# A change to a kernel

A Trainium2 kernel in Tile. Each change is traced through the code before it is run; then its result is given, and at the end why.

## The inputs

From the reference program:

~~~python
D_MODEL = 1024
BATCH = 1
SEQ = 1024
DEPTH = 1
GM_WIDTH = D_MODEL
GM_GROUPS = 8
GM_GROUP_DIM = GM_WIDTH // GM_GROUPS
GM_CHUNK = 128
SSM_D_INNER = 2 * D_MODEL
SSM_HEAD_DIM = 64
SSM_HEADS = SSM_D_INNER // SSM_HEAD_DIM
SSM_GROUPS = 8
SSM_HEADS_PER_GROUP = SSM_HEADS // SSM_GROUPS
SSM_STATE = 128
SSM_CONV = 4
SSM_CHUNK = 128
SSM_CONV_DIM = SSM_D_INNER + 2 * SSM_GROUPS * SSM_STATE
N_BRANCH = 2
SPLITS = (
    GM_WIDTH,
    2 * GM_WIDTH,
    3 * GM_WIDTH,
    3 * GM_WIDTH + SSM_D_INNER,
    3 * GM_WIDTH + SSM_D_INNER + SSM_CONV_DIM,
    3 * GM_WIDTH + SSM_D_INNER + SSM_CONV_DIM + SSM_HEADS,
    3 * GM_WIDTH + SSM_D_INNER + SSM_CONV_DIM + SSM_HEADS + D_MODEL,
)
N_IN = 3 * GM_WIDTH + SSM_D_INNER + SSM_CONV_DIM + SSM_HEADS + N_BRANCH * D_MODEL
EPS = 1e-6
kernel_name = "hybrid_gmlp_ssd_gated_merge"
_drawn_inputs = setup_inputs
def setup_inputs(seed: int = 0) -> dict:
    key = jax.random.key(seed)
    ks = jax.random.split(key, 24)
    nrm = jax.random.normal
    L, D = DEPTH, D_MODEL
    dt0 = jnp.exp(jax.random.uniform(ks[10], (L, SSM_HEADS), minval=np.log(1e-3), maxval=np.log(1e-1)))
    return {
        "x": nrm(ks[0], (BATCH, SEQ, D), jnp.float32),
        "c": nrm(ks[1], (BATCH, D), jnp.float32),
        "ada_w": nrm(ks[2], (L, D, 3 * D), jnp.float32) * D ** -0.5,
        "ada_b": 0.01 * nrm(ks[3], (L, 3 * D), jnp.float32),
        "norm_w": 1.0 + 0.1 * nrm(ks[4], (L, D), jnp.float32),
        "w_in": nrm(ks[5], (L, D, N_IN), jnp.float32) * D ** -0.5,
        "gm_ln_w": 1.0 + 0.1 * nrm(ks[6], (L, GM_WIDTH), jnp.float32),
        "gm_ln_b": 0.01 * nrm(ks[7], (L, GM_WIDTH), jnp.float32),
        "gm_ws": nrm(ks[8], (L, GM_GROUPS, GM_CHUNK, GM_CHUNK), jnp.float32) * GM_CHUNK ** -0.5,
        "gm_bs": 1.0 + 0.1 * nrm(ks[9], (L, GM_GROUPS, GM_CHUNK), jnp.float32),
        "conv_w": nrm(ks[11], (L, SSM_CONV, SSM_CONV_DIM), jnp.float32) * SSM_CONV ** -0.5,
        "conv_b": 0.01 * nrm(ks[12], (L, SSM_CONV_DIM), jnp.float32),
        "dt_bias": dt0 + jnp.log(-jnp.expm1(-dt0)),
        "a_log": jnp.log(jax.random.uniform(ks[13], (L, SSM_HEADS), minval=1.0, maxval=16.0)),
        "d_skip": 1.0 + 0.1 * nrm(ks[14], (L, SSM_HEADS), jnp.float32),
        "ssm_norm_w": 1.0 + 0.1 * nrm(ks[15], (L, SSM_D_INNER), jnp.float32),
        "w_proj_a": nrm(ks[16], (L, GM_WIDTH, D), jnp.float32) * GM_WIDTH ** -0.5,
        "w_proj_b": nrm(ks[17], (L, SSM_D_INNER, D), jnp.float32) * SSM_D_INNER ** -0.5,
        "w_out": nrm(ks[18], (L, D, D), jnp.float32) * D ** -0.5,
        "final_norm_w": 1.0 + 0.1 * nrm(ks[19], (D,), jnp.float32),
    }
def setup_inputs(seed=0):
    import zlib
    import numpy as np
    out = dict(_drawn_inputs(seed))
    spreads = {}
    factors = {'ada_b': 5.493,
     'gm_ln_w': 3.422,
     'gm_ln_b': 39.527,
     'conv_b': 24.003,
     'd_skip': 20.294,
     'gm_bs': 2.72}
    for name, (base, spread) in spreads.items():
        noise = np.random.default_rng([zlib.crc32(name.encode()), seed]).standard_normal(out[name].shape)
        drawn = base * np.exp(spread * noise) if base else spread * noise
        out[name] = __import__('jax').numpy.asarray(drawn.astype(out[name].dtype))
    for name, factor in factors.items():
        out[name] = (out[name] * factor).astype(out[name].dtype)
    return out
~~~

## The kernel

This version passes the check below. Parts that the changes do not touch are left out, as marked.

~~~python
from contextlib import ExitStack
import concourse.bass as bass
import concourse.tile as tile
from concourse import mybir
from concourse._compat import with_exitstack
from concourse.masks import make_identity
F32 = mybir.dt.float32
F32R = mybir.dt.float32r
I32 = mybir.dt.int32
AF = mybir.ActivationFunctionType
ALU = mybir.AluOpType
PSUM = bass.MemoryType.PSUM
DRAM = bass.MemoryType.DRAM
P = 128
D = 1024
S = 1024
KT = D // P
NCH = S // P
NG = 8
HPG = 4
NH = 32
HD = 64
EPS = 1e-6
COL_U, COL_V, COL_ZG = 0, 1024, 2048
COL_Z = 3072
COL_XBC = 5120
COL_DT = 9216
COL_GA, COL_GB = 9248, 10272
@with_exitstack
def hybrid_kernel(
    ctx: ExitStack,
    tc: tile.TileContext,
    x, c, ada_w, ada_b, norm_w, w_in, gm_ln_w, gm_ln_b, gm_ws, gm_bs, conv_w, conv_b,
    dt_bias, a_log, d_skip, ssm_norm_w, w_proj_a, w_proj_b, w_out, final_norm_w,
    out,
):
    nc = tc.nc
    V, A, G, PE = nc.vector, nc.scalar, nc.gpsimd, nc.tensor
    ctx.enter_context(nc.allow_non_contiguous_dma(reason="small parameter vectors"))
    x, out = x[0], out[0]
    ada_w, w_in, gm_ws, gm_bs = ada_w[0], w_in[0], gm_ws[0], gm_bs[0]
    w_proj_a, w_proj_b, w_out = w_proj_a[0], w_proj_b[0], w_out[0]
    dram = ctx.enter_context(tc.tile_pool(name="dram", bufs=1, space=DRAM))
    def dt_(shape, name):
        return dram.tile(shape, F32, name=name, tag=name)
    acs_d = dt_([NG, 4, HPG, 256], "acs_d")
    rs_d = [dt_([1, S], f"rs_d{g}") for g in range(NG)]
    v_d = dt_([NG, P, NCH * P], "v_d")
    ya_d = [dt_([P, S], f"ya_d{g}") for g in range(NG)]
    mt_d = [dt_([P, S], f"mt_d{g}") for g in range(NG)]
    yb_d = [dt_([P, S], f"yb_d{n}") for n in range(2 * NG)]
    wo_d = [dt_([P, D], f"wo_d{k}") for k in range(KT)]
    th_d = dt_([2 * D, S], "th_d")
    s_d = [dt_([P, 4, 6, 256], f"s_d{g}") for g in range(NG)]
    const = ctx.enter_context(tc.tile_pool(name="const", bufs=1))
    def cst(shape, name, dt=F32):
        return const.tile(shape, dt, name=name, tag=name)
    pin = tc.keep_in_program_order
    def mm(acc, l, r, first=True, last=True):
        pin(PE.matmul(acc, l, r, start=first, stop=last))
    def tp(dst, src, idn):
        pin(PE.transpose(dst, src, idn))
    def f32(t):
        return t.bitcast(F32)
    def load(dst, src):
        pin(nc.sync.dma_start(dst, src))
    def store(dst, src):
        nc.scalar.dma_start(dst, src)
    ident = cst([P, P], "ident")
    make_identity(nc, ident)
    ones = cst([P, P], "ones")
    G.memset(ones, 1.0)
    tri = cst([P, P], "tri")
    G.affine_select(out=tri, in_=ones, compare_op=ALU.is_ge, fill=0.0, base=0,
                    pattern=[[1, P]], channel_multiplier=-1)
    nhalf = cst([P, NCH], "nhalf")
    V.memset(nhalf, -0.5)
    def rsqrt(dst, v, tmp):
        V.tensor_scalar(dst.bitcast(I32), v.bitcast(I32), -0.5, float(0x5F3759DF),
                        op0=ALU.mult, op1=ALU.add)
        for _ in range(3):
            V.tensor_mul(tmp, dst, dst)
            V.scalar_tensor_tensor(tmp, tmp, -0.5, v, op0=ALU.mult, op1=ALU.mult)
            V.scalar_tensor_tensor(dst, tmp, 1.5, dst, op0=ALU.add, op1=ALU.mult)
    par = cst([P, P], "par")
    par2 = cst([P, P], "par2")
    cwt = cst([P, P], "cwt")
    dtb = cst([P, NH], "dtb")
    abc = cst([P, NH], "abc")
    dskt = cst([P, 16], "dskt")
    dsk = cst([P, NH], "dsk")
    sc = cst([P, KT], "sc")
    dthq = cst([P, NCH * NH], "dthq")
    dde = cst([P, NCH * NH], "dde")
    nacs = cst([P, NCH * NH], "nacs")
    cd = cst([P, NCH * NH], "cd")
    ssq = cst([P, NG * NCH], "ssq")
    conv_wt = cwt.rearrange("p (k i) -> p k i", k=4)
    conv_bt = par2[:, 0:32]
    snw = par2[:, 32:48]
    lnw = par2[:, 48:56]
    lnb = par2[:, 56:64]
    hpool = tc.tile_pool(name="hpool", bufs=1, reuse_waits="tile")
    hp = hpool.__enter__()
    BN = ("b11", "t2", "t3", "t1", "t4", "b21", "b22")
    bop = {}
    for nm in BN:
        bop[nm] = [[hp.tile([P, 512], F32R, name=f"{nm}{v}{k}", tag=f"{nm}{v}{k}") for k in range(4)] for v in "hl"]
    KS = (0, 4, 1, 5, 2, 6, 3, 7)
    W0 = 288
    NB0 = 3
    ps0 = tc.tile_pool(name="ps0", bufs=1, space=PSUM)
    psum0 = ps0.__enter__()
    def ax(name, tag="pm"):
        return psum0.tile([P, 512], F32, name=name, tag=tag, bufs=1)
    with tc.tile_pool(name="p0", bufs=1, reuse_waits="tile") as p0:
        pxs = {(0, 0): ax("px0_0", "px")}
        pp = ax("pp")
        accw = [psum0.tile([P, 1024], F32, name=f"acc{i}", tag=f"acc{i}") for i in range(NB0)]
        accs = [[t[:, 0:512], t[:, 512:1024]] for t in accw]
        xt = [p0.tile([P, D], F32, name=f"x{t}", tag=f"x{t}") for t in range(NCH)]
        aw, wk = {}, {}
        pms, mds, hhs = {}, {}, {}
        def aw_tile(n):
            return p0.tile([P, KT, 2, P], F32, name=f"aw{n}", tag="aw", bufs=2)
        def hf_tile(k, h):
            return p0.tile([P, 512], F32, name=f"hf{k}_{h}", tag="hf", bufs=8)
        aw[0] = aw_tile(0)
        hfs = {(0, 0): hf_tile(0, 0)}
        pk = p0.tile([P, P], F32, name="pk", tag="pk")
        V.memset(pk, 0.0)
        scz = p0.tile([P, KT, 32], F32, name="scz", tag="scz")
        V.memset(scz, 0.0)
        pkb = p0.tile([P, 2, P], F32, name="pkb", tag="pkb")
        V.memset(pkb[:, 0], 0.0)
        at = 0
        for src, n in [(c, 8), (norm_w, 8), (ada_b, 24)]:
            load(pk[at : at + n, :], src[0].rearrange("(r q) -> r q", q=P))
            at += n
        def load_aw(n):
            k = KS[n]
            if n:
                aw[n] = aw_tile(n)
            for j in range(2):
                load(aw[n][:, :, j, :],
                     ada_w[:, j * D + k * P : j * D + (k + 1) * P].rearrange("(k p) c -> p k c", p=P))
        def load_w0(n):
            k = KS[n]
            raw = p0.tile([P, W0], F32, name=f"w0r{n}", tag="w0r", bufs=2)
            hi = p0.tile([P, W0], F32R, name=f"w0h{n}", tag="w0h", bufs=2)
            lo = p0.tile([P, W0], F32R, name=f"w0l{n}", tag="w0l", bufs=2)
            load(raw, w_in[k * P : (k + 1) * P, COL_DT : COL_DT + W0])
            wk[n] = (raw, hi, lo)
        def split_w0(n):
            raw, hi, lo = wk[n]
            pin(A.copy(hi, raw))
            pin(V.tensor_sub(lo, raw, f32(hi)))
        def load_x(ts):
            for t in ts:
                load(xt[t], x[t * P : (t + 1) * P, :])
        load_x(range(4))
        load_aw(0)
        load_w0(0)
        load_x(range(4, NCH))
        load_aw(1)
        load_w0(1)
        at = 0
        for src, n in [(conv_b, 32), (ssm_norm_w, 16), (gm_ln_w, 8), (gm_ln_b, 8)]:
            load(pkb[at : at + n, 0], src[0].rearrange("(r q) -> r q", q=P))
            at += n
        load(pkb[:, 1], conv_w[0].rearrange("k (i q) -> (k i) q", q=P))
        tp(pp[:, 0:P], pk, ident)
        pin(V.tensor_copy(par, pp[:, 0:P]))
        pin(V.tensor_scalar_add(par[:, 24:32], par[:, 24:32], 1.0))
        pin(A.activation(sc, par[:, 0:8], AF.Tanh, scale=0.5))
        pin(V.scalar_tensor_tensor(sc, sc, 1.0, par[:, 0:8], op0=ALU.add, op1=ALU.mult))
        pin(V.tensor_scalar_mul(sc, sc, 0.5))
        pin(V.tensor_copy(scz[:, :, 0:1], sc.unsqueeze(2)))
        def matvec(n):
            pms[n] = pm = ax(f"pm{n}")
            for i in range(KT):
                q = i % 4
                mm(pm[32 * q : 32 * q + 32, 0:256], scz[:, i, :], aw[n][:, i].rearrange("p j c -> p (j c)"),
                   i < 4, i >= 4)
            row = p0.tile([P, 256], F32, name=f"row{n}", tag="row", bufs=2)
            pin(V.tensor_copy(row, pm[:, 0:256]) if n == 0 else A.copy(row, pm[:, 0:256]))
            mds[n] = row
        def modulation(n):
            k, pm, row = KS[n], pms[n], mds[n]
            for j in range(2):
                mm(pm[:, 256 + j : 257 + j], row[:, j * P : (j + 1) * P], ones[:, 0:1])
            md = p0.tile([P, 2], F32, name=f"md{n}", tag="md", bufs=3)
            pin(V.tensor_add(md[:, 0:1], pm[:, 256:257], par[:, 16 + k : 17 + k]))
            pin(V.scalar_tensor_tensor(md[:, 1:2], pm[:, 257:258], par[:, 24 + k : 25 + k], par[:, 8 + k : 9 + k],
                                       op0=ALU.add, op1=ALU.mult))
            mds[n] = md
        def transposes(n, h):
            k = KS[n]
            px = pxs[n, h] if n + h == 0 else ax(f"px{n}_{h}", "px")
            for i in range(4):
                tp(px[:, i * P : (i + 1) * P], xt[4 * h + i][:, k * P : (k + 1) * P], ident)
            pxs[n, h] = px
        def rows_of_h(n, h):
            k, md, px = KS[n], mds[n], pxs[n, h]
            if k < 4 and h:
                hh = p0.tile([P, 512], F32R, name=f"b12h{k}", tag="b12h", bufs=2)
                hl = p0.tile([P, 512], F32R, name=f"b12l{k}", tag="b12l", bufs=2)
            else:
                nm = ("b11" if k < 4 else ("b21", "b22")[h])
                hh, hl = bop[nm][0][k % 4], bop[nm][1][k % 4]
            if n + h:
                hfs[k, h] = hf_tile(k, h)
            hf = hfs[k, h]
            if n + h:
                pin(A.activation(hf, px, AF.Identity, scale=md[:, 1:2], bias=md[:, 0:1]))
            else:
                pin(V.tensor_scalar(hf, px, md[:, 1:2], md[:, 0:1], op0=ALU.mult, op1=ALU.add))
            pin(V.tensor_copy(hh, hf))
            pin(V.tensor_sub(hl, hf, f32(hh)))
            hhs[n, h] = (hh, hl)
        def t_split(nm, k, t, eng):
            hi, lo = bop[nm][0][k], bop[nm][1][k]
            pin(A.copy(hi, t))
            pin(eng.tensor_sub(lo, t, f32(hi)))
        def t_first(k):
            b11, b12 = hfs[k, 0], hfs[k, 1]
            pin(V.tensor_sub(b11, b12, b11))
            t_split("t1", k, b11, G if k == 3 else V)
        def t_second(k):
            b11, b12, b22 = hfs[k, 0], hfs[k, 1], hfs[k + 4, 1]
            pin(V.tensor_sub(b12, b22, b12))
            pin(V.tensor_sub(b22, b22, b11))
        def t_third(k):
            b21, b22 = hfs[k + 4, 0], hfs[k + 4, 1]
            pin(V.tensor_sub(b21, b21, b22))
            t_split("t2", k, b22, V)
        def t_parts(k):
            t_split("t3", k, hfs[k, 1], G if k == 3 else V)
            t_split("t4", k, hfs[k + 4, 0], V)
        def first_products(n):
            raw, wh, wl = wk[n]
            for h in halves(n):
                hh, hl = hhs[n, h]
                for lw, r in ((wh, hh), (wl, hh), (wh, hl)):
                    for i, c0 in enumerate((0, 32, 160)):
                        mm(accs[i][h], lw[:, c0 : c0 + P], r, n == 0 and lw is wh and r is hh,
                           n == KT - 1 and r is hl)
                        yield
        def halves(n):
            return (0, 1) if KS[n] < 4 else (1, 0)
        sq0 = p0.tile([P, NCH], F32, name="sq0", tag="sq0")
        rs = p0.tile([P, NCH], F32, name="rs", tag="rs")
        junk = p0.tile([P, D], F32, name="junk", tag="junk")
        def square(t):
            pin(A.activation(junk, xt[t], AF.Square, accum_out=sq0[:, t : t + 1]))
        def factors(b):
            bs = slice(4 * b, 4 * b + 4)
            pin(V.tensor_scalar(sq0[:, bs], sq0[:, bs], 1.0 / D, EPS, op0=ALU.mult, op1=ALU.add))
            pin(G.tensor_tensor(rs[:, bs], sq0[:, bs], nhalf[:, bs], op=ALU.pow))
        def normed(t, half, eng):
            part = xt[t][:, half * 512 : (half + 1) * 512]
            if eng is A:
                pin(A.mul(part, part, rs[:, t : t + 1]))
            else:
                pin(V.tensor_scalar_mul(part, part, rs[:, t : t + 1]))
        for t in range(4):
            square(t)
        factors(0)
        for t in range(4):
            normed(t, 0, V)
        transposes(0, 0)
        split_w0(0)
        for t in range(4):
            normed(t, 1, V)
        matvec(0)
        modulation(0)
        rows_of_h(0, 0)
        for t in range(4, NCH):
            square(t)
        factors(1)
        for half in range(2):
            for t in range(4, NCH):
                normed(t, half, A if t > 5 else V)
        split_w0(1)
        def prepare(n):
            if n == 1:
                return {
                    9: lambda: (transposes(0, 1), matvec(1), rows_of_h(0, 1)),
                    12: lambda: (transposes(1, 1), modulation(1), rows_of_h(1, 1)),
                    16: lambda: (transposes(1, 0), rows_of_h(1, 0)),
                }
            a, b = halves(n)
            return {
                1: lambda: matvec(n),
                3: lambda: transposes(n, a),
                5: lambda: (modulation(n), rows_of_h(n, a)),
                11: lambda: (transposes(n, b), rows_of_h(n, b)),
            }
        def small_parameters():
            pp = ax("pp1")
            for i in range(2):
                tp(pp[:, i * P : (i + 1) * P], pkb[:, i], ident)
            for i in range(2):
                pin(V.tensor_copy((par2, cwt)[i], pp[:, i * P : (i + 1) * P]))
            pin(V.tensor_scalar_mul(snw, snw, 0.5))
            for hh in range(2):
                part = slice(hh * HD, (hh + 1) * HD)
                pin(V.tensor_scalar_mul(dskt[part, :], dsk.rearrange("p (i h) -> p i h", h=2)[part, :, hh], 0.5))
        for n in range(KT):
            k = KS[n]
            todo = prepare(n + 1) if n + 1 < KT else {}
            for at, _ in enumerate(first_products(n), 1):
                if at == 1 and n + 2 < KT:
                    load_aw(n + 2)
                    load_w0(n + 2)
                if at == 1 and n == 1:
                    load(dtb, dt_bias.to_broadcast([P, NH]))
                    load(abc, a_log.to_broadcast([P, NH]))
                    load(dsk, d_skip.to_broadcast([P, NH]))
                if at == (2 if n == KT - 1 else 7) and k >= 4:
                    t_third(k - 4)
                if at == (2 if n == KT - 1 else 13) and k >= 4:
                    t_parts(k - 4)
                if at == 7 and n and k < 4:
                    t_first(k)
                if at in todo:
                    todo[at]()
                if at == 17 and n == 0:
                    t_first(k)
                if k < 4 and at == (18 if n == 0 else 9 if n == KT - 2 else 13):
                    t_second(k)
                if at == 2 and 0 < n < KT - 1:
                    split_w0(n + 1)
                if n == 4 and at == 8:
                    small_parameters()
    wpool = tc.tile_pool(name="wpool", bufs=1, reuse_waits="tile")
    wp = wpool.__enter__()
    wspool = tc.tile_pool(name="wspool", bufs=1, reuse_waits="tile")
    wsp = wspool.__enter__()
    w4pool = tc.tile_pool(name="w4pool", bufs=1, side="right", reuse_waits="tile")
    w4p = w4pool.__enter__()
    gmpool = tc.tile_pool(name="gmpool", bufs=1, side="right", reuse_waits="tile")
    gm = gmpool.__enter__()
    w4 = [w4p, 6]
    def wide(name, dt=F32):
        return w4[0].tile([P, S], dt, name=name, tag="w4", bufs=w4[1])
    dtt = gm.tile([P, S], F32, name="dtt", tag="dtt")
    def first_blocks():
        for h in range(2):
            V.tensor_copy(dtt[0:NH, h * 512 : (h + 1) * 512], accs[0][h][0:NH, :])
        for i in (1, 2):
            sg = wide(f"sg{i}")
            for h in range(2):
                pin(A.activation(sg[:, h * 512 : (h + 1) * 512], accs[i][h], AF.Tanh, scale=0.5))
            store(th_d[(i - 1) * P : i * P, :], sg)
    def bank(name):
        return psum.tile([P, 512], F32, name=name, tag="bk", bufs=8)
    tasks = []
    slot = [0]
    def later(delay, f, *a):
        tasks.append((slot[0] + delay, f, a))
    def run_tasks():
        slot[0] += 1
        due = [t for t in tasks if t[0] <= slot[0]]
        for t in due:
            tasks.remove(t)
            t[1](*t[2])
    def wt(name, tag, bufs, dt=F32R):
        return (wsp if tag == "ws" else wp).tile([P, 512], dt, name=name, tag=tag, bufs=bufs)
    def split(name, t, keep):
        hi, lo = wt(f"{name}h", "wh", 8), wt(f"{name}l", "wl", 8)
        keep(A.copy(hi, t))
        keep(V.tensor_sub(lo, t, f32(hi)))
        return hi, lo
    def pair_weights(name, c1, c2, pinned=False):
        a = {}
        for nm, col, k0 in (("11", c1, 0), ("21", c2, 0), ("22", c2, 4), ("12", c1, 4)):
            a[nm] = t = wt(f"a{nm}{name}", "ws", 8, F32)
            load(t.rearrange("p (k c) -> p k c", k=4),
                 w_in[k0 * P : (k0 + 4) * P, col : col + P].rearrange("(k p) c -> p k c", p=P))
        s1, s2, s4 = (wt(f"s{i}{name}", "ws", 8, F32) for i in (1, 2, 4))
        s3 = a["21"]
        keep = pin if pinned else lambda i: i
        G.tensor_add(s1, s3, a["22"])
        G.tensor_sub(s2, s1, a["11"])
        G.tensor_sub(s3, a["11"], s3)
        G.tensor_sub(s4, a["12"], s2)
        ops = {}
        for nm, t in (("p1", a["11"]), ("p6", s2), ("p7", s3), ("p5", s1), ("p4", a["22"]), ("p2", a["12"]),
                      ("p3", s4)):
            ops[nm] = split(f"{nm}{name}", t, keep)
            if pinned and nm == "p1":
                first_blocks()
                keep = lambda i: i
        return ops
    def product(ps, l, bn, first=True):
        (lh, ll), (rh, rl) = l, bop[bn]
        for n, (lw, r) in enumerate(((lh, rh), (lh, rl), (ll, rh))):
            for k in range(4):
                pin(PE.matmul(ps, lw[:, k * P : (k + 1) * P], r[k], start=first and n + k == 0,
                              stop=n == 2 and k == 3, skip_group_check=not first))
        run_tasks()
    def pair(name, ops, done2, done1, after=lambda n: None):
        pa, pb, pe, pc, pd = (bank(f"{n}{name}") for n in "abecd")
        product(pa, ops["p1"], "b11")
        c1 = wide(f"c1{name}")
        u2 = c1[:, 512:1024]
        with tc.high_priority():
            A.copy(u2, pa)
        after(0)
        product(pb, ops["p6"], "t2")
        with tc.high_priority():
            V.tensor_add(u2, u2, pb)
        after(1)
        c2 = wide(f"c2{name}")
        product(pe, ops["p7"], "t3")
        u3 = c2[:, 0:512]
        with tc.high_priority():
            V.tensor_add(u3, u2, pe)
        after(2)
        product(pc, ops["p5"], "t1")
        with tc.high_priority():
            V.tensor_add(c2[:, 512:1024], u3, pc)
        after(3)
        product(pd, ops["p4"], "t4")
        with tc.high_priority():
            V.tensor_add(u3, u3, pd)
        after(4)
        done2(c2)
        product(pa, ops["p2"], "b21", False)
        with tc.high_priority():
            A.copy(c1[:, 0:512], pa)
        product(pc, ops["p3"], "b22", False)
        with tc.high_priority():
            V.tensor_add(u2, u2, pc)
        done1(c1)
    wst = gm.tile([P, NG, P], F32, name="wst", tag="wst")
    bsb = gm.tile([P, D], F32, name="bsb", tag="bsb")
    bst = gm.tile([P, NCH, NG, 6], F32, name="bst", tag="bst")
    mv = gm.tile([P, NCH, 2], F32, name="mv", tag="mv")
    vr = gm.tile([P, 3, NCH], F32, name="vr", tag="vr")
    def dt_part1():
        n = NCH * NH
        v3 = lambda t: t.rearrange("p (a b) -> p a b", a=NCH)
        bc = lambda t: t.unsqueeze(1).to_broadcast([P, NCH, NH])
        sm1 = wide("sm1").rearrange("p (a n) -> p a n", a=4)
        sm2 = wide("sm2").rearrange("p (a n) -> p a n", a=4)
        e, q, pl, dtr = (sm1[:, i] for i in range(4))
        dth, adt = sm2[:, 0], sm2[:, 1]
        pt = bank("pdtt")
        for ch in range(NCH):
            tp(pt[:, ch * NH : (ch + 1) * NH], dtt[0:NH, ch * P : (ch + 1) * P], ident[0:NH, 0:NH])
        V.tensor_tensor(v3(dtr), v3(pt[:, 0:n]), bc(dtb), op=ALU.add)
        V.scalar_tensor_tensor(e, dtr, -1.0, dtr, op0=ALU.mult, op1=ALU.max)
        A.activation(e, e, AF.Exp, scale=-1.0)
        later(2, dt_part1b, e, q, pl, dtr, dth, adt)
    def dt_part1b(e, q, pl, dtr, dth, adt):
        V.tensor_scalar_add(q, e, 2.0)
        V.reciprocal(q, q)
        V.tensor_mul(e, e, q)
        V.tensor_mul(q, e, e)
        V.tensor_scalar_mul(pl, q, 1.0 / 19)
        later(2, dt_part1c, e, q, pl, dtr, dth, adt, (17, 15, 13, 11))
    def dt_part1c(e, q, pl, dtr, dth, adt, ms):
        for m in ms:
            V.scalar_tensor_tensor(pl, pl, 1.0 / m, q, op0=ALU.add, op1=ALU.mult)
        if ms[-1] == 11:
            later(2, dt_part1c, e, q, pl, dtr, dth, adt, (9, 7, 5, 3))
        else:
            later(2, dt_part1d, e, pl, dtr, dth, adt)
    def dt_part1d(e, pl, dtr, dth, adt):
        v3 = lambda t: t.rearrange("p (a b) -> p a b", a=NCH)
        bc = lambda t: t.unsqueeze(1).to_broadcast([P, NCH, NH])
        V.scalar_tensor_tensor(pl, pl, 1.0, e, op0=ALU.add, op1=ALU.mult)
        V.tensor_scalar(dtr, dtr, 0.0, 0.5, op0=ALU.max, op1=ALU.mult)
        V.tensor_add(dth, dtr, pl)
        pin(A.activation(abc, abc, AF.Exp))
        pin(V.tensor_scalar_mul(abc, abc, -2.0))
        V.tensor_mul(v3(adt), v3(dth), bc(abc))
        V.tensor_scalar_mul(dthq, dth, 0.25)
        later(4, dt_part2, dth, adt)
    def dt_part2(dth, adt):
        n = NCH * NH
        pa = bank("pacs")
        mm(pa[:, 0:n], tri, adt)
        mm(pa[:, n : 2 * n], ones, adt)
        V.tensor_scalar_mul(nacs, pa[:, 0:n], -1.0)
        A.activation(cd, pa[:, n : 2 * n], AF.Exp)
        V.tensor_add(dde, pa[:, n : 2 * n], nacs)
        A.activation(dde, dde, AF.Exp)
        V.tensor_mul(dde, dde, dthq)
        later(3, dt_part3)
    def dt_part3():
        act = wide("act")[0:NH, :]
        for q in range(2):
            pt = bank(f"pact{q}")
            for i in range(4):
                ch = q * 4 + i
                tp(pt[0:NH, i * P : (i + 1) * P], nacs[:, ch * NH : (ch + 1) * NH], ident)
            V.tensor_scalar_mul(act[:, q * 512 : (q + 1) * 512], pt[0:NH, :], -1.0)
        for g in range(NG):
            store(acs_d[g].rearrange("s h t -> h s t"),
                  act[HPG * g : HPG * (g + 1), :].rearrange("h (s t) -> h s t", s=4))
    def mix_weights():
        load(bsb, gm_bs.rearrange("g t -> (g t)").unsqueeze(0).to_broadcast([P, D]))
        wsn = wide("wsn").rearrange("p (g s) -> p g s", g=NG)
        load(wsn, gm_ws.rearrange("g t s -> t g s"))
        G.affine_select(out=wsn, in_=wsn, compare_op=ALU.is_ge, fill=0.0, base=0,
                        pattern=[[0, NG], [-1, P]], channel_multiplier=1)
        later(4, mix_weights2, wsn)
    def mix_weights2(wsn):
        for q in range(2):
            pw = bank(f"pw{q}")
            for i in range(4):
                tp(pw[:, i * P : (i + 1) * P], wsn[:, q * 4 + i, :], ident)
            V.tensor_copy(wst[:, q * 4 : q * 4 + 4, :], pw.rearrange("p (a b) -> p a b", a=4))
        later(3, mix_weights3)
    def mix_weights3():
        for q in range(2):
            pr = bank(f"prs{q}")
            mm(pr, ones, wst[:, q * 4 : q * 4 + 4, :].rearrange("p a b -> p (a b)"))
            for i in range(4):
                g = q * 4 + i
                gs = slice(g * P, (g + 1) * P)
                V.scalar_tensor_tensor(bsb[:, gs], pr[:, i * P : (i + 1) * P], lnb[:, g : g + 1], bsb[:, gs],
                                       op0=ALU.mult, op1=ALU.add)
    gacc = [None]
    def gate_part(ks):
# ... lines 529 to 537 left out
        if ks[-1] == KT - 1:
            gb = gm.tile([P, D], F32, name="gb", tag="bsb")
            load(gb, ada_b[:, 2048:3072].to_broadcast([P, D]))
            later(3, gate_part2, gb)
    def gate_part2(gb):
        for n in range(2):
            pg = bank(f"pg{n}")
            ns = slice(n * 512, (n + 1) * 512)
            mm(pg, ones, gacc[0][:, ns])
            V.tensor_add(gb[:, ns], pg, gb[:, ns])
        V.tensor_scalar_mul(gb, gb, 0.5)
        for k in range(KT):
            later(7 + 11 * k, gated_weights, gb, k)
    def gated_weights(gb, k):
        w = wide(f"wog{k}")
        load(w, w_out[k * P : (k + 1) * P, :])
        G.tensor_mul(w, w, gb)
        store(wo_d[k], w)
    def v_done(g):
        def done(cv):
            A.activation(cv, cv, AF.Gelu_apprx_tanh)
            vn = wide(f"vn{g}")
            later(2, v_natural, g, cv, vn, 0)
            later(3, v_natural, g, cv, vn, 1)
        return done
    def v_natural(g, cv, vn, q):
        pt = bank(f"pv{g}_{q}")
        for i in range(4):
            ch = 4 * q + i
            tp(pt[:, i * P : (i + 1) * P], cv[:, ch * P : (ch + 1) * P], ident)
        for i in range(4):
            V.bn_stats(bst[:, 4 * q + i, g, :], pt[:, i * P : (i + 1) * P])
        A.copy(vn[:, q * 512 : (q + 1) * 512], pt)
        if q:
            store(v_d[g], vn)
    def v_stats():
        for ch in range(NCH):
            V.bn_aggr(mv[:, ch, :], bst[:, ch])
        V.tensor_scalar_add(vr[:, 0, :], mv[:, :, 1], EPS)
        rsqrt(vr[:, 1, :], vr[:, 0, :], vr[:, 2, :])
    vns = {}
    def mix_load(g):
        vns[g] = vn = wide(f"vm{g}")
        load(vn, v_d[g])
        for ch in range(NCH):
            cs = slice(ch * P, (ch + 1) * P)
            V.tensor_scalar(vn[:, cs], vn[:, cs], mv[:, ch, 0:1], vr[:, 1, ch : ch + 1],
                            op0=ALU.subtract, op1=ALU.mult)
    def mix(g):
# ... lines 587 to 589 left out
        for q in range(2):
            pm = bank(f"mix{g}_{q}")
            for i in range(4):
                ch = 4 * q + i
                mm(pm[:, i * P : (i + 1) * P], vn[:, ch * P : (ch + 1) * P], wst[:, g, :])
            V.scalar_tensor_tensor(
                ya[:, q * 512 : (q + 1) * 512].rearrange("p (a b) -> p a b", a=4),
# ... lines 597 to 599 left out
    def zg_done(g):
        def done(cz):
            th = wide(f"tz{g}")
            A.activation(th, cz, AF.Tanh, scale=0.5)
            V.scalar_tensor_tensor(cz, th, 1.0, cz, op0=ALU.add, op1=ALU.mult)
            V.scalar_tensor_tensor(vns[g], cz, 0.5, vns[g], op0=ALU.mult, op1=ALU.mult)
        return done
    def u_done(g):
        def done(cu):
            A.activation(cu, cu, AF.Gelu_apprx_tanh)
            G.tensor_mul(cu, cu, vns[g])
            store(ya_d[g], cu)
        return done
    def conv_done(i, g, r):
        def done(cc):
            ac = wide(f"ac{i}")
            A.activation(ac, cc, AF.Identity, scale=conv_wt[:, 3, i : i + 1], bias=conv_bt[:, i : i + 1])
            for s in (1, 2, 3):
                V.scalar_tensor_tensor(ac[:, s:], cc[:, : S - s], conv_wt[:, 3 - s, i : i + 1], ac[:, s:],
                                       op0=ALU.mult, op1=ALU.add)
            A.activation(cc, ac, AF.Tanh, scale=0.5)
            V.scalar_tensor_tensor(ac, cc, 1.0, ac, op0=ALU.add, op1=ALU.mult)
            store(s_d[g][:, :, r, :], ac.rearrange("p (s t) -> p s t", s=4))
        return done
    def z_done(g, j):
        def done(cz):
            th = wide(f"tz{g}_{j}")
            A.activation(th, cz, AF.Tanh, scale=0.5)
            V.scalar_tensor_tensor(cz, th, 1.0, cz, op0=ALU.add, op1=ALU.mult)
            store(s_d[g][:, :, 4 + j, :], cz.rearrange("p (s t) -> p s t", s=4))
        return done
    def gate_done(i):
        def done(cg):
            A.activation(cg, cg, AF.Tanh, scale=0.5)
            store(th_d[i * P : (i + 1) * P, :], cg)
        return done
    def gcol(i):
        return (COL_GA if i < 8 else COL_GB) + (i % 8) * P
# ... lines 638 to 661 left out
        for _ in range(take if convs or len(light) < 3 else len(light)):
# ... lines 663 to 665 left out
    def fac(t, g, s):
        return t.rearrange("p (c h) -> p c h", h=NH)[:, 2 * s : 2 * s + 2, HPG * g : HPG * (g + 1)]
    NSET = 5
    nstep, nst = [0], [0]
    class Group:
        def __init__(self, g):
            self.g, self.pre, self.st, self.yz, self.y = g, {}, None, {}, {}
        def fetch(self, s):
# ... lines 674 to 677 left out
            dcy = pool.tile([P, HPG, 2, P], F32, name=f"dcy{nm}", tag="dcy", bufs=b)
            load(dcy.rearrange("p h i l -> p (h i l)"),
                 acs_d[g, s].rearrange("h t -> (h t)").unsqueeze(0).to_broadcast([P, HPG * 256]))
            sl = pool.tile([P, 6, 256], F32, name=f"sl{nm}", tag="sl", bufs=b)
            load(sl, s_d[g][:, s])
            if n < 2:
                ea = p2r.tile([P, 2, 256], F32, name=f"ea{nm}", tag="ea", bufs=2)
# ... lines 685 to 700 left out
        def prep(self, s):
# ... lines 702 to 704 left out
            for i in range(2):
                tsl = slice(i * P, (i + 1) * P)
                mm(pc[:, i * P : (i + 1) * P], sl[:, 1, tsl], sl[:, 0, tsl])
                tp(pc[:, 256 + i * P : 256 + (i + 1) * P], sl[:, 1, tsl], ident)
                tp(px[:, i * 256 : i * 256 + P], sl[:, 2, tsl], ident)
                tp(px[:, i * 256 + P : i * 256 + 256], sl[:, 3, tsl], ident)
            x4 = px.rearrange("p (i h w) -> p i h w", i=2, h=HPG)
            xs = []
            for v, f in (("xd", dthq), ("xe", dde)):
                t = p2x.tile([P, 512], F32, name=f"{v}{nm}", tag=v, bufs=3)
# ... lines 715 to 719 left out
            bn = p2x.tile([P, 256], F32, name=f"bn{nm}", tag="bn", bufs=3)
            A.copy(bn, pc[:, 256:512])
            self.pre[s] = (sl, dcy, bn, xs[0], xs[1], ea)
        def front(self, s):
            g, nm = self.g, f"{self.g}_{s}"
            sl, dcy, bn, xd, xe, ea = self.pre[s]
            v3 = lambda t: t.rearrange("p (h w) -> p h w", h=HPG)
            yi = bank(f"yi{nm}")
            for i in range(2):
                for h in range(HPG):
                    j, hh = h // 2, h % 2
                    mm(yi[hh * HD : (hh + 1) * HD, j * 256 + i * P : j * 256 + (i + 1) * P],
                       xd[:, i * 256 + h * HD : i * 256 + (h + 1) * HD], dcy[:, h, i, :])
            sp = bank(f"sp{nm}")
            self.y[s] = yi
            self.sts = [self.st]
            for i in range(2 if s < NCH // 2 - 1 else 1):
                mm(sp[:, i * 256 : (i + 1) * 256], bn[:, i * P : (i + 1) * P], xe[:, i * 256 : (i + 1) * 256])
            for i in range(2 if s < NCH // 2 - 1 else 1):
                pool, tag, b = st_r[nst[0] % 4 if nst[0] % 4 < 3 else 2]
                nst[0] += 1
                s2 = pool.tile([P, 512 if pool is hp else 256], F32, name=f"st{nm}_{i}", tag=tag, bufs=b)[:, 0:256]
# ... lines 742 to 749 left out
        def back(self, s):
            sl = self.pre[s][0]
            yn = bank(f"yn{self.g}_{s}")
            for i in range(2):
                if self.sts[i] is not None:
                    for j in range(2):
                        mm(yn[:, j * 256 + i * P : j * 256 + (i + 1) * P], self.sts[i][:, j * P : (j + 1) * P],
                           sl[:, 0, i * P : (i + 1) * P])
            self.evacuate(s, self.y.pop(s), yn)
            if s % 2:
                self.post(s // 2)
        def evacuate(self, s, yi, yn):
            g, nm = self.g, f"{self.g}_{s}"
            sl, ea = self.pre[s][0], self.pre[s][5]
            if s % 2 == 0:
                self.yz[s // 2] = p2r.tile([P, 2, 512], F32, name=f"yz{nm}", tag="w4", bufs=4)
# ... lines 766 to 775 left out
        def post(self, q):
            g = self.g
            for j in range(2):
                store(yb_d[2 * g + j][:, q * 512 : (q + 1) * 512], self.yz[q][:, j])
            yz = self.yz[q]
            if g < NG - 2 or q == 0:
                later(5, self.squares, yz, [yz[:, j] for j in range(2)])
                later(12, self.post2, q, yz[:, 0])
            else:
                sq = [turn(r, f"sq{g}", F32) for r in (y1_r, ym_r)]
                later(1, self.squares, yz, sq)
                later(8, self.post2, q, sq[0])
        def squares(self, yz, sq):
            for j in range(2):
                A.activation(sq[j], yz[:, j], AF.Square)
            G.tensor_add(sq[0], sq[0], sq[1])
        def post2(self, q, sq):
            g = self.g
            pq = bank(f"pq{g}_{q}")
            for i in range(4):
                mm(pq[:, i : i + 1], sq[:, i * P : (i + 1) * P], ones[:, 0:1])
            V.tensor_scalar(ssq[:, g * NCH + q * 4 : g * NCH + q * 4 + 4], pq[:, 0:4], 1.0 / 1024, EPS,
                            op0=ALU.mult, op1=ALU.add)
            if q == 1:
                c8 = slice(g * NCH, (g + 1) * NCH)
                G.tensor_tensor(ssq[:, c8], ssq[:, c8], nhalf, op=ALU.pow)
                if g < NG - 2:
                    later(8, self.post3)
        def post3(self):
            g = self.g
            pr = rows_bank[0](f"pr{g}")
            tp(pr[0:NCH, 0:P], ssq[:, g * NCH : (g + 1) * NCH], ident)
            row = (cwt, tri)[g % 2][0:NCH, :]
            V.tensor_copy(row, pr[0:NCH, 0:P])
            store(rs_d[g].rearrange("o (c p) -> (o c) p", p=P), row)
# ... lines 811 to 814 left out
    def fetch(n):
        while done_f[0] < min(n, len(order)):
            g, s = order[done_f[0]]
            groups[g].fetch(s)
            done_f[0] += 1
    def decays(n):
        while done_d[0] < min(n, len(order)):
            g, s = order[done_d[0]]
            groups[g].decay(s)
            done_d[0] += 1
    def start_ssd():
        fetch(2)
        for n in range(2):
            later(3, decays, n + 1)
            g, s = order[n]
            later(9 + n, groups[g].prep, s)
    def stats():
        v_stats()
        mix_load(0)
# ... lines 834 to 839 left out
    def take(name, tag=None, dt=F32R):
        return hp.tile([P, 512], dt, name=name, tag=tag or room.pop(0))
    def ring(n):
        return [room.pop(0) for _ in range(n)], [0]
    def turn(r, name, dt=F32R):
        tags, at = r
        at[0] += 1
        return take(name, tags[(at[0] - 1) % len(tags)], dt)
    def ya_load(k):
        yh, yl = ([take(f"y{v}{k}{i}") for i in range(2)] for v in "hl")
        for i in range(2):
            load(f32(yl[i]), ya_d[k][:, i * 512 : (i + 1) * 512])
        ya_raw[k] = yh, yl
    def ya_operand(k):
        yh, yl = ya_raw[k]
        for i in range(2):
            A.copy(yh[i], f32(yl[i]))
            (V if (k + i) % 2 else G).tensor_sub(yl[i], f32(yl[i]), f32(yh[i]))
        yas.append((yh, yl))
    war_r, wah_r, wal_r = [], [], []
    def wa_load(dd):
        war[dd] = []
        for i in range(2):
            wr = turn(war_r[0], f"wa{dd}_{i}", F32)
            load(wr.rearrange("p (k c) -> p k c", k=4),
                 w_proj_a[i * 512 : (i + 1) * 512, dd * P : (dd + 1) * P].rearrange("(k p) c -> p k c", p=P))
            war[dd].append(wr)
    def wa_block(dd):
        was[dd] = []
        for i, wr in enumerate(war.pop(dd)):
            wh, wl = turn(wah_r[0], f"wah{dd}_{i}"), turn(wal_r[0], f"wal{dd}_{i}")
            A.copy(wh, wr)
            V.tensor_sub(wl, wr, f32(wh))
            was[dd].append((wh, wl))
# ... lines 874 to 892 left out
    held = []
    ops = pair_weights(*todo[0][:3], pinned=True)
    ps0.__exit__(None, None, None)
    ps1 = tc.tile_pool(name="ps1", bufs=1, space=PSUM, reuse_waits="tile")
    psum = ps1.__enter__()
    p2r = None
    for n, (name, _, _, d1, d2, g) in enumerate(todo):
        if n == 4:
            later(5, stats)
        if n == len(jobs):
# ... lines 903 to 906 left out
            p2rpool = tc.tile_pool(name="p2r", bufs=1, side="right", reuse_waits="tile")
# ... lines 908 to 911 left out
        if n + 2 == len(todo):
            wspool.__exit__(None, None, None)
            p2xpool = tc.tile_pool(name="p2x", bufs=1, side="right", reuse_waits="tile")
# ... lines 915 to 920 left out
        if n + 1 == len(todo):
            pair(name, ops, lambda t: held.append((d2, t)), lambda t: held.append((d1, t)), beside)
        else:
            pair(name, ops, d2, d1)
        ops = nxt
    wpool.__exit__(None, None, None)
    p2qpool = tc.tile_pool(name="p2q", bufs=1, side="right", reuse_waits="tile")
    p2q = p2qpool.__enter__()
    def proj_a():
        for dd in range(KT):
# ... lines 931 to 938 left out
            for k in range(KT):
# ... lines 940 to 942 left out
                for n, (lw, r) in enumerate(((wh, yh), (wh, yl), (wl, yh))):
                    for h in range(2):
                        mm(pms[h], lw[:, ks], r[h], k + n == 0, k == KT - 1 and n == 2)
                    yield
                if k == KT // 2 - 1 and dd + 1 < KT:
                    wa_block(dd + 1)
            keep = pin if dd == KT - 1 else lambda i: i
            for h in range(2):
                keep(V.scalar_tensor_tensor(ths[h], ths[h], 1.0, pms[h], op0=ALU.add, op1=ALU.mult))
# ... lines 952 to 969 left out
    def draw(n):
        for _ in range(n):
            next(fill, None)
    def item(f, s):
        with tc.high_priority():
            f(s)
        run_tasks()
# ... lines 977 to 990 left out
    p4apool = tc.tile_pool(name="p4a", bufs=1, side="right", reuse_waits="tile")
    p4a = p4apool.__enter__()
    y9 = [None]
    def y8(name, odd):
        return (y9[0] if odd else p4a).tile([P, S], F32R, name=name, tag="y8", bufs=8)
    rb = [None]
    def tg_tile(name):
        return p4a.tile([P, S], F32, name=name, tag="tg", bufs=4)
    def operand_load(pn, i):
        n = pn * 4 + i
        yh, yl = [y8(f"y{v}{n}", pn % 2) for v in "hl"]
        yr = p4a.tile([P, S], F32, name=f"yrb{n}", tag="yr", bufs=3)
        load(yr, yb_d[n])
        if n % 2 == 0:
            rb[0] = p4a.tile([P, S], F32, name=f"rb{n}", tag="rb", bufs=2)
            load(rb[0], rs_d[n // 2].to_broadcast([P, S]))
        return n, yh, yl, yr, rb[0]
    def operand_parts(n, yh, yl, yr, rb):
        keep = pin if n < 4 else lambda i: i
        keep(V.scalar_tensor_tensor(yr, yr, snw[:, n : n + 1], rb, op0=ALU.mult, op1=ALU.mult))
        keep(A.copy(yh, yr))
        keep(V.tensor_sub(yl, yr, f32(yh)))
        return yh, yl
    def operand(pn, i):
        return operand_parts(*operand_load(pn, i))
    def wblock(pn, dd):
        wr = p4a.tile([P, 512], F32, name=f"wbr{pn}_{dd}", tag="wbr", bufs=3)
        hi = p4a.tile([P, 512], F32R, name=f"wbh{pn}_{dd}", tag="wbh", bufs=3)
        lo = p4a.tile([P, 512], F32R, name=f"wbl{pn}_{dd}", tag="wbl", bufs=3)
        load(wr.rearrange("p (k c) -> p k c", k=4),
             w_proj_b[pn * 512 : (pn + 1) * 512, dd * P : (dd + 1) * P].rearrange("(k p) c -> p k c", p=P))
        A.copy(hi, wr)
        G.tensor_sub(lo, wr, f32(hi))
        return hi, lo
    seq = [(pn, dd) for pn in range(4) for dd in range(KT)]
    wbs, tgs = {}, {}
    def ask(i):
        if i < len(seq):
            wbs[i] = wblock(*seq[i])
        if 0 < i <= len(seq):
            pn, dd = seq[i - 1]
            tgs[i - 1] = tg_first.pop() if i == 1 else tg_tile(f"tg{pn}_{dd}")
            load(tgs[i - 1], th_d[(KT + dd) * P : (KT + dd + 1) * P, :])
# ... lines 1034 to 1038 left out
    for _ in fill:
# ... lines 1040 to 1045 left out
    ps3 = ctx.enter_context(tc.tile_pool(name="ps3", bufs=1, space=PSUM, reuse_waits="tile"))
    def pj_tile(name):
        return ps3.tile([P, 1024], F32, name=name, tag="pj", bufs=2)
    def one(name):
        return ps3.tile([P, 512], F32, name=name, tag="one", bufs=4)
    y_tile = tr_tile = one
    with tc.tile_pool(name="p4", bufs=1, reuse_waits="tile") as p4:
        y9[0] = p4
        def mtile(name, dt=F32):
            return p4.tile([P, S], dt, name=name, tag="m", bufs=17)
# ... lines 1056 to 1058 left out
        def out_weights(ks):
            for k in ks:
                wr = p4a.tile([P, D], F32, name=f"wor{k}", tag="yr", bufs=3)
                load(wr, wo_d[k])
                wh = y8(f"woh{k}", k >= 4)
                wl = y8(f"wol{k}", k >= 4)
                A.copy(wh, wr)
                G.tensor_sub(wl, wr, f32(wh))
                wo.append((wh, wl))
        for pn in range(4):
            yhl = nxt
            for dd in range(KT):
# ... lines 1071 to 1080 left out
                for k in range(4):
                    ks = slice(k * P, (k + 1) * P)
                    rh, rl = yhl[k]
                    for m, (lw, r) in enumerate(((wh, rh), (wh, rl), (wl, rh))):
                        for h in range(2):
                            hs = slice(h * 512, (h + 1) * 512)
                            mm(ps[:, hs], lw[:, ks], r[:, hs], k + m == 0, k == 3 and m == 2)
                if dd == 1 and pn < 3:
                    nxt = []
# ... lines 1090 to 1102 left out
        fnw = p4a.tile([P, D], F32, name="fnw", tag="rb", bufs=2)
        load(fnw, final_norm_w.unsqueeze(0).to_broadcast([P, D]))
        def inv_root(sq):
            y, t, v = sq[:, 2:3], sq[:, 3:4], sq[:, 1:2]
            V.tensor_scalar(t, sq[:, 0:1], 1.0 / D, EPS, op0=ALU.mult, op1=ALU.add)
            V.tensor_scalar(y.bitcast(I32), t.bitcast(I32), -0.5, float(0x5F3759DF), op0=ALU.mult, op1=ALU.add)
            V.tensor_scalar_mul(v, t, -0.5)
            for _ in range(3):
                V.scalar_tensor_tensor(t, y, y, v, op0=ALU.mult, op1=ALU.mult)
                V.scalar_tensor_tensor(y, t, 1.5, y, op0=ALU.add, op1=ALU.mult)
            return y
        def out_product(ps, t, k, cs):
            tsl = slice(t * P, (t + 1) * P)
            for a, b in ((0, 0), (0, 1), (1, 0)):
                mm(ps, mhl[k][a][:, tsl], wo[k][b][:, cs], k + a + b == 0, k == KT - 1 and a == 1)
        xrs = {}
        def ask_x(t):
            xrs[t] = tg_tile(f"xr{t}")
            load(xrs[t], x[t * P : (t + 1) * P, :])
# ... lines 1122 to 1129 left out
        for t in range(NCH):
# ... lines 1131 to 1135 left out
            sq = p4.tile([P, 4], F32, name=f"sq{t}", tag="sq", bufs=2)
            last = t == NCH - 1
            if last:
                py = [f(f"po{t}_{h}") for h, f in enumerate((y_tile, y_tile, tr_tile))]
                pieces = [(py[0], 0, 512), (py[1][:, 0:256], 512, 256), (py[2][:, 0:256], 768, 256)]
                part = p4.tile([P, 4], F32, name="part", tag="part")
# ... lines 1142 to 1166 left out
_INS = ["x", "c", "ada_w", "ada_b", "norm_w", "w_in", "gm_ln_w", "gm_ln_b", "gm_ws", "gm_bs", "conv_w", "conv_b",
        "dt_bias", "a_log", "d_skip", "ssm_norm_w", "w_proj_a", "w_proj_b", "w_out", "final_norm_w"]
_OUTS = [((1, 1024, 1024), "float32")]
def kernel(**inputs):
# ... lines 1171 to 1177 left out
    for name in _INS:
        a = _np.ascontiguousarray(inputs[name])
        arrays[f"in_{name}_dram"] = a
        args.append(nc.dram_tensor(f"in_{name}_dram", a.shape, _mybir.dt.from_np(a.dtype), kind="ExternalInput").ap())
    for i, (shape, dtype) in enumerate(_OUTS):
        dt = _mybir.dt.from_np(_np.dtype(dtype))
        args.append(nc.dram_tensor(f"out_{i}_dram", shape, dt, kind="ExternalOutput").ap())
# ... lines 1185 to 1190 left out
~~~

## The check

Each version is built for the chip and then run in the instruction-level simulator with its race detector on. The run must end, and the outputs must be finite and agree with the reference within bounds. A version can fail by a data race, a semaphore race, a deadlock, NaN or inf, wrong values, a read of memory that it has not written, or a refusal by the build. The simulator fills memory that was never written with NaN and refuses most reads of bytes that still belong to an earlier tile. Tile gives a tile its slot at its first write; tiles of one tag take their slots in the order in which the code first writes them, while other ready work may be reordered; a deadlock over slots is found when the kernel is built. The race detector takes semaphore waits and drains, with what follows from them, as order. Queue order serves between TensorE's matmuls and transposes, except in the row-tile case below; on another engine it does not order a compute instruction's write after an earlier compute instruction's read, whatever the distance. It also counts as data races, when nothing orders them, two engines on one PSUM bank and 32-partition quadrant, reads included; two matmuls from different row tiles of one tiling mode into one bank and quadrant; and two Pool instructions in which different Q7 cores both read or both write the same 16 partitions, the cores being counted from each operand's start partition. A wait on an engine's compute instruction covers its earlier compute instructions. Most reads of SBUF or PSUM bytes last written under another tensor's name are refused, padding included.

## Change 1, to the kernel above

~~~diff
--- before.py
+++ after.py
@@ -169,8 +169,12 @@
             load(pkb[at : at + n, 0], src[0].rearrange("(r q) -> r q", q=P))
             at += n
         load(pkb[:, 1], conv_w[0].rearrange("k (i q) -> (k i) q", q=P))
+        def warm(n):
+            for _ in range(n):
+                mm(accs[2][1][:, 0:P], ident, ones)
         tp(pp[:, 0:P], pk, ident)
         pin(V.tensor_copy(par, pp[:, 0:P]))
+        warm(36)
         pin(V.tensor_scalar_add(par[:, 24:32], par[:, 24:32], 1.0))
         pin(A.activation(sc, par[:, 0:8], AF.Tanh, scale=0.5))
         pin(V.scalar_tensor_tensor(sc, sc, 1.0, par[:, 0:8], op0=ALU.add, op1=ALU.mult))
@@ -273,7 +277,9 @@
         for t in range(4):
             normed(t, 1, V)
         matvec(0)
+        warm(3)
         modulation(0)
+        warm(8)
         rows_of_h(0, 0)
         for t in range(4, NCH):
             square(t)
@@ -285,7 +291,7 @@
         def prepare(n):
             if n == 1:
                 return {
-                    9: lambda: (transposes(0, 1), matvec(1), rows_of_h(0, 1)),
+                    9: lambda: (transposes(0, 1), rows_of_h(0, 1), matvec(1)),
                     12: lambda: (transposes(1, 1), modulation(1), rows_of_h(1, 1)),
                     16: lambda: (transposes(1, 0), rows_of_h(1, 0)),
                 }
~~~

### Trace

1. The diff, hunk by hunk.
 - Hunk 1 adds `warm(n)`: n matmuls into `accs[2][1][:, 0:P]`, stationary `ident`, moving `ones`, with `first` and `last` both default True. It calls `warm(36)` after the copy of `pp` into `par`.
 - Hunk 2 adds `warm(3)` between `matvec(0)` and `modulation(0)`, and `warm(8)` before `rows_of_h(0, 0)`.
 - Hunk 3 swaps `matvec(1)` and `rows_of_h(0, 1)` at step 9 of product 0. It touches tags "aw", "scz", "pm", "px", "md", "hf", "b12h", "b12l" and "row".

2. Operands of `warm`. `ident` and `ones` are `cst([P, P])` tiles in F32 in SBUF. `make_identity` and `G.memset(ones, 1.0)` write them at the top, before any `warm` call, so both are written under their own names and Tile tracks the reads. Shapes are K=128, M=128, N=128. The output is 128 fp32 columns, 512 bytes inside one bank. The kernel already runs F32 matmuls with `ones` as the moving side (`modulation`) and with `ident` as an operand (`tp`). The operands are legal.

3. Which bank? `accw[2]` is [P, 1024] F32, 4 KiB, two banks; `accs[2][1]` is its second half, one whole bank. PSUM holds "px" 1, "pm" 1 and three accumulators of 2 banks, which is 8. `warm` adds no tile. `acc2` now gets its slot at the first `warm`, before `acc0` and `acc1`. Each is a tag of its own with one tile, so no tile of the tag precedes it and no wait arises.

4. Does junk from `warm` survive into the sum? All matmuls go through `pin`, so TensorE takes them in code order: 36, then `transposes(0, 0)`, `matvec(0)`, 3, `modulation(0)`, 8, and only then `first_products(0)`.
 - In product 0, `halves(0)` is (0, 1). For h=1, step 10 covers i=0, step 11 i=1 and step 12 i=2.
 - Step 12 is `mm(accs[2][1], lw[:, 160:288], r, n == 0 and lw is wh and r is hh, ...)`, with start True.
 - By the Trainium skill's PSUM page, such a matmul clears the bits of the whole bank over the quadrants it writes and overwrites its output. Here the output is all 512 columns and 128 partitions, so the identity times ones is gone.
 - Step 15 (`wl`, `hh`) and step 18 (`wh`, `hl`) have start False and accumulate.
 - Products 1 to 7 never start again, and no `warm` call lies after product 0 begins. The last matmul, n=7 with `r is hl`, stops the group. The values are unaffected.

5. Can an open group be cut by `warm`? Each `warm` matmul starts and stops its own group, and no group of `accs[2][1]` is open before step 12. The group in `pm0` between `matvec(0)` and `modulation(0)` is in the "pm" bank, a different zero region. Its four quadrants stop at i ≥ 4, before `warm(3)`. That one closes too.

6. A race in the bank? Before `first_blocks` no other engine reads `acc2`; the evacuation follows the last product. Writes from TensorE to TensorE rest on queue order, except across row tiles. `warm` and the products all use K=128, the full row extent, so no second row tile appears. `matvec` uses 32-column outputs but also K=128, and in another bank.

7. New waits and a cycle? `warm(36)` waits only for `ident` and `ones`. `warm(3)` stands in front of `modulation(0)`, whose matmul waits for `row`, copied by VectorE from `pm0`. That copy waits on `matvec(0)`, which is earlier on TensorE. `warm(8)` depends on nothing that `rows_of_h(0, 0)` yields. No edge points backwards.

8. The swap at step 9. `rows_of_h(0, 1)` needs `mds[0]`, which is `md0` since `modulation(0)`, and `pxs[0, 1]`, set by `transposes(0, 1)` just before. It needs nothing from `matvec(1)`, which sets `pms[1]` and `mds[1]` only.
 - ScalarE now has `activation(hf, px)` and then `A.copy(row, pm1)`; the first waits for the transposes, the second for `matvec(1)`. TensorE holds them in that same order.
 - Does `matvec(1)` wait for a slot held by something later? "pm" has one slot: `pp`, `pm0`, `pm1`. The last readers of `pm0` are the two VectorE instructions of `modulation(0)`, earlier in the code. "row" has 2 slots and `row1` is its second tile.
 - "hf" keeps its first-write order, (0,0), (0,1), then the rest; "b12h" and "b12l" likewise, since `matvec` touches none of them.
 - `hhs[0, 1]` is set at step 9, and the generator reads it when resumed for step 10. `modulation(1)` at step 12 still finds `row1` and `pm1`.

9. The remaining neighbours: `px1_1` at step 12 reuses the single "px" slot after the activation of step 9, as before. `t_first(0)` at 17 reads `hfs[0, 0]` and `hfs[0, 1]`, both written.

10. Weighing: no fault was found. The riskiest access is the scratch write into `accs[2][1]`, a live accumulator; it is closed by the start expression `n == 0 and lw is wh and r is hh`, which covers the whole bank after the last `warm`. The forecast is that the version builds, runs to the end and agrees with the reference.

Verdict before the run: it passes the check (chance of passing: 96 in 100).

### Result

The version passed the check.

## Why change 1 passed

A near version deadlocked:

~~~text
DeadlockException: Deadlock detected!
Tile aw2_371 (needed by I-372, InstDMACopy from kernel.py::66) is waiting for a slot of tag 'aw' of pool 'p0' (bufs=2); all of that tag's slots are held by aw0_221, aw1_246.
Tile pm0_324 (needed by I-325, InstMatmult from kernel.py::60) is waiting for a slot of tag 'pm' of pool 'ps0' (bufs=1); all of that tag's slots are held by pp_209.
If the tiles on a line above must be live at the same time, raise bufs= for their tag or give some of them another tag.
  line 1191, in kernel: with _tile.TileContext(nc, schedule_with_timeline_sim=True) as tc:
~~~

From that version to this one:

~~~diff
--- before.py
+++ after.py
@@ -172,5 +172,5 @@
         def warm(n):
             for _ in range(n):
-                mm(pp[:, 256 : 256 + P], ident, ones)
+                mm(accs[2][1][:, 0:P], ident, ones)
         tp(pp[:, 0:P], pk, ident)
         pin(V.tensor_copy(par, pp[:, 0:P]))
~~~

The weak point is where the scratch matmuls land, because `warm` is called on both sides of a slot change. Tag "pm" has one slot: `pp` holds it, then `pm0`. `ax("pm0")` gets the slot at the first matmul of `matvec(0)`, after `pp` is released, and a release waits for all accessors of the tile.

With `mm(pp[:, 256 : 256 + P], ident, ones)`, `warm(3)` and `warm(8)` access `pp` after `matvec(0)`. Since `mm` pins program order, these accesses cannot move ahead of the matmul that needs the slot. The message shows this: `pm0_324` waits for "pm", held by `pp_209`. Its other line, `aw2_371` waiting behind `aw0_221` and `aw1_246`, likely follows from it, because `matvec(0)` reads `aw[0]`.

`mm(accs[2][1][:, 0:P], ident, ones)` writes `acc2`, whose tag has one tile, so no tile waits for its slot in that pool; `pp` is last read by the copy into `par`. The scratch values are harmless: the first product into `accs[2][1]` carries start (`n == 0 and lw is wh and r is hh`) and overwrites all 512 columns and 128 partitions, as the Trainium skill's PSUM page states for `first_mm`.

The deciding rule, one slot released only after a tile's last access, comes from the message and the code.

On a chip. No chip run of this version is shown, and a pass in the simulator leaves that open.

The trace in hindsight. The forecast was right. Steps 3 and 4 decided it: `acc2` has its own tag with a single tile, and the 12th product step restarts the whole bank after the last `warm`. Step 7 closed the wait cycle and step 8 followed the single "pm" slot through `pp`, `pm0`, `pm1`, though neither says that a scratch target in `pp` would hold that slot. The recount agrees: 2 + 6 = 8 banks, 36 + 3 + 8 = 47 scratch matmuls, all before product 0, and steps 12, 15 and 18 for `accs[2][1]`. No step rested on left-out lines. The pass settles for the simulator that the swap of `rows_of_h(0, 1)` and `matvec(1)` brings no slot cycle.

To carry over. When pinned filler matmuls are added, check that their target tile is not accessed after the next tile of its tag, with all slots in use, is first written. If the target is a live accumulator, check that its first real matmul restarts every column and partition the filler wrote.
